# Reusing H1's last row sum in the H0 nodes, with a new steady-state issue order and new placement of the row loads

A Trainium2 kernel in Tile, reviewed for correctness before it was run.

## The reference

~~~python
import numpy as np
def setup_inputs():
    B, S, D, K = 8, 4096, 512, 8
    return {
        "x": np.random.randn(B, S, D).astype(np.float32),
        "kernel": np.random.randn(K, D, D).astype(np.float32),
    }
def reference(x, kernel):
    B, S, D = x.shape
    K = kernel.shape[0]
    out = np.zeros_like(x)
    for k in range(K):
        if k == 0:
            shifted = x
        else:
            shifted = np.concatenate([np.zeros((B, k, D), dtype=np.float32), x[:, :-k, :]], axis=1)
        out += np.matmul(shifted, kernel[k])
    return out.astype(np.float32)
import numpy as _np_drawn
_drawn = setup_inputs
def setup_inputs():
    _np_drawn.random.seed(254267279)
    return _drawn()
~~~

## The kernel before

This version passed the check below.

~~~python
from contextlib import ExitStack
import concourse.bass as bass
import concourse.tile as tile
from concourse import bass_utils, mybir
from concourse._compat import with_exitstack
from concourse.masks import make_identity
LO, HI, MID = 0, 1, 2
H1, H0, MI, PL = 0, 1, 2, 3
LEAF, EARLY = (3, 4), 6
@with_exitstack
def kernel_body(
    ctx: ExitStack,
    tc: tile.TileContext,
    x: bass.AP,
    kernel: bass.AP,
    out: bass.AP,
):
    nc = tc.nc
    B, S, D = x.shape
    K = kernel.shape[0]
    P = 128
    DC = D // P
    RUN = B * S // P
    G = S // RUN
    HEAD, STEP, R = K // 2, 12, 20
    NB = (RUN - HEAD) // STEP
    assert K == 8 and D == 512 and S % RUN == 0 and RUN == HEAD + NB * STEP
    bf = mybir.dt.bfloat16
    f32 = mybir.dt.float32
    ADD = mybir.AluOpType.add
    SUB = mybir.AluOpType.subtract
    MUL = mybir.AluOpType.mult
    PSUM = bass.MemoryType.PSUM
    xr = x.rearrange("b (g t) d -> (b g) t d", t=RUN)
    orr = out.rearrange("b (g t) d -> (b g) t d", t=RUN)
    kr = kernel.rearrange("k (c p) d -> p c k d", p=P)
    wpool = ctx.enter_context(tc.tile_pool(name="w", bufs=1))
    spool = ctx.enter_context(tc.tile_pool(name="s", bufs=1))
    ypool = ctx.enter_context(tc.tile_pool(name="y", bufs=5))
    dpool = ctx.enter_context(tc.tile_pool(name="xd", bufs=RUN // 4 - 3, space=bass.MemoryType.DRAM))
    ppool = ctx.enter_context(tc.tile_pool(name="p", bufs=1, space=PSUM))
    ctx.enter_context(tc.manual_schedule())
    W = {}
    for a in (H1, H0, MI):
        for b_ in (LO, HI, MID):
            for c_ in (LO, HI, MID):
                if a != H0 or b_ == MID or c_ != MID:
                    W[a, b_, c_] = wpool.tile([P, DC, D], bf, name=f"w{a}{b_}{c_}")
    WP = wpool.tile([P, 9 * DC, D], bf, name="w3")
    for i, bc in enumerate(((MID, HI), (MID, LO), (MID, MID), (LO, MID), (HI, MID),
                            (LO, HI), (HI, HI), (LO, LO), (HI, LO))):
        W[(PL, *bc)] = WP[:, DC * i:DC * i + DC]
    WX = wpool.tile([P, 9, D], bf, name="w4")
    W[H0, LO, MID], W[H0, HI, MID] = WX[:, 0:DC], WX[:, DC:2 * DC]
    XR = spool.tile([P, R, D], bf, name="XR")
    Z = spool.tile([P, 11, D], bf, name="Z")
    S = spool.tile([P, 5, D], bf, name="S")
    F = spool.tile([P, 4, D], bf, name="F")
    DT = spool.tile([P, D], f32, name="DT")
    ident = spool.tile([P, P], bf, name="ident")
    def wide(z):
        return z.bitcast(f32).rearrange("p (t b) d -> p t (b d)", b=2)
    H, zero = WP[:, 0:8], DT.bitcast(bf)[:, 0:D]
    xin = {0: W[MI, MID, MID], 4: W[MI, MID, HI], 8: W[MI, MID, LO]}
    last = {}
    def tt(o, a, b, op):
        last["dve"] = nc.vector.tensor_tensor(out=o, in0=a, in1=b, op=op)
    def stt(o, a, by, b, op):
        last["dve"] = nc.vector.scalar_tensor_tensor(out=o, in0=a, scalar=by, in1=b, op0=MUL, op1=op)
    def pair(k):
        return ppool.tile([P, 2, D], f32, name=f"pp{k}")
    def load(o, src):
        return nc.gpsimd.dma_start(out=o, in_=src)
    def rows(o, t, n):
        return load(o, xr[:, t:t + n, :])
    def transpose(t, src):
        o = place(t)
        nc.sync.dma_start_transpose(
            out=XR[:, o:o + 4, :].rearrange("p j (c m) -> p (j c) m", m=P),
            in_=src.rearrange("p j d -> p (j d)"))
    xd = {}
    def load_x(t):
        if t < RUN:
            xd[t] = dpool.tile([P, 4, D], bf, name="xd")
            return rows(xd[t], t, 4)
    def behind(i):
        tc.add_manual_dep(i.ins, last["dve"].ins.name,
                          mybir.DependencyInfo(mybir.DependencyClass.Sync, mybir.DependencyReason.DATA),
                          reason="behind")
    def transpose_x(t):
        if t < RUN:
            transpose(t, xd[t])
    def place(t):
        return (t + 4) % R
    def product(bank, comp, w, start):
        for c in range(DC):
            nc.tensor.matmul(bank, lhsT=comp[:, c * P:(c + 1) * P], rhs=w[:, c, :],
                             start=start and c == 0, stop=c == DC - 1,
                             skip_group_check=True)
    class Node:
        def __init__(self, k, t, a):
            self.k, self.t, self.a = k, t, a
            self.z, self.o = Z, 4 if a in (MI, H0) else 0
            self.leaf = k in LEAF
            self.s = WX[:, 0:5] if k <= EARLY and k % 2 else S
            if k <= EARLY:
                self.A = WX[:, 5 + 2 * (k % 2):7 + 2 * (k % 2)]
            elif self.o:
                self.A = Z[:, 0:2]
            else:
                self.A = Z[:, 9:11]
            self.p = {}
    def zsum(o, t0, t1, n, op):
        done = 0
        while done < n:
            p0, p1 = place(t0 + done), place(t1 + done)
            m = min(n - done, R - p0, R - p1)
            tt(Z[:, o + done:o + done + m], XR[:, p0:p0 + m], XR[:, p1:p1 + m], op)
            done += m
    def node_z(n):
        t = n.t
        if n.a == PL:
            zsum(0, t - 3, t + 1, 7, ADD)
        elif n.a == MI:
            zsum(4, t + 1, t - 3, 7, SUB)
        elif n.a == H1:
            zsum(0, t - 7, t + 1, 7, SUB)
        else:
            zsum(7, t, t + 8, 4, SUB)
    def node_A(n):
        tt(n.A, n.z[:, n.o + 2:n.o + 4], n.z[:, n.o + 3:n.o + 5], ADD)
    def node_s(n):
        tt(n.s, n.z[:, n.o:n.o + 5], n.z[:, n.o + 2:n.o + 7], ADD)
    def node_F(n, b_):
        if not n.leaf:
            s = n.s
            tt(F[:, 2 * b_:2 * b_ + 2], s[:, 2 * b_:2 * b_ + 2], s[:, 2 * b_ + 1:2 * b_ + 3], ADD)
    def comps(n):
        s, a = n.s, n.A
        return (n.z[:, n.o + 3], [a[:, 0], a[:, 1]], [s[:, j] for j in range(5)],
                [F[:, j] for j in range(4)])
    def node_a1(n):
        n.q = pair(3)
        u, a, _, _ = comps(n)
        if n.leaf:
            product(n.q[:, 1], u, W[n.a, MID, MID], True)
            nc.scalar.mul(out=n.q[:, 0], in_=n.q[:, 1], mul=-1.0)
        else:
            product(n.q[:, 1], a[1], W[n.a, MID, HI], True)
            nc.scalar.copy(out=n.q[:, 0], in_=n.q[:, 1])
    def node_a0(n):
        product(n.q[:, 0], comps(n)[1][0], W[n.a, MID, LO], False)
    def node_u(n):
        u, a, _, _ = comps(n)
        if n.leaf:
            product(n.q[:, 1], a[1], W[n.a, MID, HI], False)
        else:
            product(n.q[:, 1], u, W[n.a, MID, MID], False)
    def node_seed(n, b_):
        n.p[b_] = pair((2 * n.k + b_) % 3)
        o, q = (n.p[b_], n.q) if n.leaf else (n.p[b_][:, 1], n.q[:, 1])
        if b_ == LO:
            nc.scalar.copy(out=o, in_=q)
        else:
            nc.scalar.mul(out=o, in_=q, mul=-1.0)
    def node_dts(n):
        if not n.leaf:
            nc.scalar.copy(out=DT, in_=n.q[:, 0])
    def node_v(n, b_):
        if not n.leaf:
            product(n.p[b_][:, 1], comps(n)[2][1 + 2 * b_], W[n.a, b_, MID], False)
    def node_d(n, b_):
        if n.leaf:
            return
        p = n.p[b_]
        if b_ == LO:
            tt(p[:, 0], DT, p[:, 1], SUB)
        else:
            stt(p[:, 0], p[:, 1], -1.0, DT, SUB)
    def node_l(n, b_, j):
        o = n.p[b_][:, j]
        if n.leaf:
            for c_ in (LO, HI):
                product(o, comps(n)[2][2 * b_ + j + c_], W[n.a, b_, c_], False)
        else:
            product(o, comps(n)[3][2 * b_ + j], W[n.a, b_, j], False)
    def store(t, y):
        nc.sync.dma_start(out=orr[:, t:t + 2, :], in_=y)
    cc, dd = {}, {}
    def y_tile():
        return ypool.tile([P, 2, D], f32, name="y")
    def node_e(n, b_):
        p, t = n.p[b_], n.t + 2 * b_
        first = n.k <= 4
        if n.a == PL:
            cc[b_] = y_tile()
            if first:
                nc.scalar.mul(out=cc[b_], in_=p, mul=0.5)
            else:
                nc.scalar.copy(out=cc[b_], in_=p)
                dd[b_] = y_tile()
                nc.scalar.mul(out=dd[b_], in_=cc[b_], mul=-0.5)
        elif n.a == MI:
            if first:
                dd[b_] = y_tile()
                stt(dd[b_], p, -0.5, cc[b_], ADD)
            else:
                stt(dd[b_], p, 0.5, dd[b_], ADD)
        elif n.a == H1:
            y = y_tile()
            tt(y, p, dd[b_], ADD if first else SUB)
            store(t, y)
        elif n.k == len(nodes) - 1 and b_ == HI:
            for j, eng in enumerate((nc.scalar, nc.sync)):
                stt(dd[b_][:, j], dd[b_][:, j], -1.0, p[:, j], SUB)
                eng.dma_start(out=orr[:, t + 8 + j, :], in_=dd[b_][:, j])
        else:
            if first:
                tt(dd[b_], dd[b_], p, SUB)
            else:
                stt(dd[b_], dd[b_], -1.0, p, SUB)
            store(t + 8, dd[b_])
    def middle(n, b_):
        stt(cc[b_], cc[b_], 2.0, dd[b_], SUB)
        store(n.t + 4 + 2 * b_, cc[b_])
    def middle_half(n, b_, j):
        behind(nc.gpsimd.tensor_tensor(out=cc[b_][:, j], in0=cc[b_][:, j], in1=dd[b_][:, j], op=ADD))
        halves[b_] = halves.get(b_, 0) + 1
        if halves[b_] % 2 == 0:
            store(n.t + 4 + 2 * b_, cc[b_])
    halves = {}
    def load_w(tap):
        n = K - 1 - tap
        load(W[n >> 2, n >> 1 & 1, n & 1], kr[:, :, tap, :])
    def terms(a, b_, c_):
        if a == MI and b_ != MID and c_ != MID:
            return W[H0, b_, c_], W[H1, b_, c_]
        if b_ == c_ == MID:
            return W[a, MID, LO], W[a, MID, HI]
        if b_ == MID:
            return W[a, HI, c_], W[a, LO, c_]
        return W[a, b_, LO], W[a, b_, HI]
    def wsum(a, b_, c_):
        p, m = terms(a, b_, c_)
        tt(W[a, b_, c_], p, m, SUB)
    def wminus(a, b_, c_):
        nc.scalar.mul(out=W[a, b_, c_], in_=terms(a, b_, c_)[1], mul=-1.0)
    def wplus(a, b_, c_):
        nc.gpsimd.dma_start(out=W[a, b_, c_], in_=terms(a, b_, c_)[0], accum_op=ADD)
    def plus(*which):
        for b_, c_ in which:
            tt(W[PL, b_, c_], W[H0, b_, c_], W[H1, b_, c_], ADD)
    bank = {}
    def fill(pw):
        for h in range(2):
            nc.tensor.matmul(pw[:, h], lhsT=zero[:, 0:P], rhs=zero, start=True, stop=True)
    def transpose_pe(name, k, src, t0, t1):
        o = pair(k).bitcast(bf).rearrange("p a (b d) -> p (a b) d", b=2)
        for t in range(t0, t1):
            for c in range(DC):
                nc.tensor.transpose(o[:, t - t0, c * P:(c + 1) * P], src[:, t, c * P:(c + 1) * P],
                                    ident)
        bank[name] = o[:, 0:t1 - t0]
    def to(z):
        return z.rearrange("p t (c m) -> p t c m", m=P)[:, :, :, 1:P]
    def prev(z):
        return z.rearrange("p t (c m) -> p t c m", m=P)[:, :, :, 0:P - 1]
    def history(eng, t, name):
        z = XR[:, place(t):place(t) + bank[name].shape[1]]
        eng(out=to(z), in_=prev(bank[name]))
        nc.vector.memset(z[:, :, 0:D:G], 0.0)
    def here(eng, t, name, a, b):
        eng(out=XR[:, place(t) + a:place(t) + b], in_=bank[name][:, a:b])
    def load_xin(t, a=0, b=4):
        rows(xin[t][:, a:b], t + a, b - a)
    XF = wide(WP[:, 8:16])
    def cast(eng, a, b):
        eng(out=xin[0][:, a:b], in_=XF[:, a:b])
    def direct(tap, t):
        n = K - 1 - tap
        product(pd[t // 2][:, t % 2], XR[:, place(t - tap)], W[n >> 2, n >> 1 & 1, n & 1], tap == 0)
    def direct_out(b_):
        y = y_tile()
        nc.scalar.copy(out=y, in_=pd[b_])
        store(2 * b_, y)
    def z_rows(n, a, b):
        zsum(a, n.t - 3 + a, n.t + 1 + a, b - a, ADD)
    def s_rows(n, a, b):
        tt(n.s[:, a:b], Z[:, a:b], Z[:, a + 2:b + 2], ADD)
    nodes = [None] + [Node(1 + 4 * k + i, HEAD + STEP * k, a) for k in range(NB)
                      for i, a in enumerate((PL, MI, H1, H0))]
    ORDER = """
        d1.1 a0.2 s.2 e0.1 z.3 F0.2 A.3 u.2 l10.1 l11.1 ga0.2 x16.0 x20.1 dt.2 e1.1 s0.2 s1.2 v0.2 v1.2 r1.6
        d0.2 F1.2 d1.2 a1.3 l01.2 a0.3 s.3 z.4 u.3 dt.3 s0.3 l00.2 gb0.2 v0.3 e0.2 l10.2 d0.3 s1.3 F0.3
        l11.2 v1.3 F1.3 l01.3 A.4 s.4 ga1.2 gb1.2 a1.4 l00.3 e1.2 d1.3 e0.3 u.4 a0.4 s1.4 l10.3 z.5 r2.2
        l11.3 s0.4 v0.4 dt.4 v1.4 A.5 a1.5 F0.4 d0.4 r0.2 F1.4 d1.4 l00.4 s.5 e1.3 l01.4 e0.4 a0.5 u.5 s0.5
        z.6 l10.4 s1.5 l11.4 v0.5 F0.5 A.6 v1.5 dt.5 d0.5 a1.6 e1.4 l01.5 x12.4 l00.5 F1.5
    """.split()
    def rows_ahead(n, i):
        d = load_x(n.t + 3 * STEP + 4 * i)
        if d:
            behind(d)
    ACTS = {
        "z": node_z, "s": node_s, "A": node_A, "a1": node_a1, "a0": node_a0, "u": node_u,
        "F0": lambda n: node_F(n, 0), "F1": lambda n: node_F(n, 1),
        "s0": lambda n: node_seed(n, 0), "s1": lambda n: node_seed(n, 1), "dt": node_dts,
        "v0": lambda n: node_v(n, 0), "v1": lambda n: node_v(n, 1),
        "d0": lambda n: node_d(n, 0), "d1": lambda n: node_d(n, 1),
        "l00": lambda n: node_l(n, 0, LO), "l01": lambda n: node_l(n, 0, HI),
        "l10": lambda n: node_l(n, 1, LO), "l11": lambda n: node_l(n, 1, HI),
        "e0": lambda n: node_e(n, 0), "e1": lambda n: node_e(n, 1),
        "g0": lambda n: middle(n, 0), "g1": lambda n: middle(n, 1),
        "ga0": lambda n: middle_half(n, 0, 0), "gb0": lambda n: middle_half(n, 0, 1),
        "ga1": lambda n: middle_half(n, 1, 0), "gb1": lambda n: middle_half(n, 1, 1),
        "x12": lambda n: transpose_x(n.t + 12), "x16": lambda n: transpose_x(n.t + 16),
        "x20": lambda n: transpose_x(n.t + 20),
        "r0": lambda n: rows_ahead(n, 0), "r1": lambda n: rows_ahead(n, 1), "r2": lambda n: rows_ahead(n, 2),
        "wl": lambda n: wsum(H0, LO, MID), "wh": lambda n: wsum(H0, HI, MID),
    }
    AHEAD = {"F0": 1, "s": 1, "z": 2, "A": 2, "a0": 1, "u": 1, "a1": 2, "b1": 1, "s0": 1, "s1": 1,
             "dt": 1, "v0": 1, "v1": 1, "d0": 1, "d1": 1}
    done = set()
    def do(name, k):
        if k < len(nodes) and (name, k) not in done:
            done.add((name, k))
            ACTS[name](nodes[k])
    def go(k, name):
        do("a1" if name == "b1" else name, k + AHEAD.get(name, 0))
    pd = {0: pair(0), 1: pair(1)}
    nc.vector.memset(zero, 0.0)
    nc.sync.dma_start(out=XF, in_=xr[:, 0:4, :])
    cast(nc.vector.tensor_copy, 2, 4)
    make_identity(nc, ident)
    for k in range(7):
        fill(pair(2 + k % 2))
    rows(H[:, 4:8], RUN - 4, 4)
    cast(nc.scalar.copy, 0, 2)
    transpose_pe("x0", 2, xin[0], 0, 4)
    load_w(0)
    load_w(4)
    fill(pair(3))
    fill(pair(3))
    here(nc.scalar.copy, 0, "x0", 0, 2)
    transpose_pe("h4", 3, H, 4, 8)
    here(nc.scalar.copy, 0, "x0", 2, 4)
    fill(pair(2))
    history(nc.scalar.copy, -4, "h4")
    direct(0, 1)
    go(3, "v0")
    go(2, "d1")
    direct(0, 0)
    direct(0, 2)
    direct(0, 3)
    direct(4, 2)
    fill(pair(2))
    load_w(1)
    direct(4, 0)
    direct(1, 1)
    direct(1, 3)
    wsum(MI, HI, HI)
    direct(1, 0)
    load_w(5)
    plus((HI, HI))
    wsum(H1, HI, MID)
    direct(4, 1)
    load_w(3)
    plus((HI, LO))
    direct(5, 1)
    go(3, "d1")
    direct(4, 3)
    wsum(MI, HI, LO)
    direct(5, 3)
    wsum(H0, MID, LO)
    load_w(7)
    wsum(PL, HI, MID)
    direct(5, 2)
    wsum(MI, HI, MID)
    direct(3, 1)
    plus((LO, LO))
    wsum(PL, MID, LO)
    direct(3, 2)
    direct(3, 3)
    rows(H[:, 1:4], RUN - 7, 3)
    direct(7, 3)
    transpose_pe("h3", 2, H, 1, 4)
    direct(1, 2)
    load_w(6)
    wsum(MI, LO, LO)
    history(nc.scalar.copy, -7, "h3")
    direct(3, 0)
    wsum(H1, MID, LO)
    direct(7, 1)
    direct(6, 1)
    direct(7, 2)
    load_w(2)
    load_xin(4)
    load_xin(8, 0, 2)
    direct(6, 0)
    wsum(H1, MID, HI)
    go(3, "F0")
    wsum(H1, MID, MID)
    direct(7, 0)
    direct(5, 0)
    plus((LO, HI))
    wsum(PL, MID, HI)
    wsum(PL, LO, MID)
    go(2, "v1")
    wsum(MI, LO, HI)
    direct(2, 1)
    transpose_pe("x4", 3, xin[4], 0, 4)
    go(3, "d0")
    load_xin(8, 2, 4)
    direct(2, 0)
    here(nc.scalar.copy, 4, "x4", 2, 4)
    load_x(12)
    here(nc.scalar.copy, 4, "x4", 0, 2)
    transpose_x(12)
    wsum(PL, MID, MID)
    transpose_pe("x8", 2, xin[8], 0, 2)
    transpose_pe("x9", 2, xin[8], 2, 4)
    here(nc.scalar.copy, 8, "x8", 0, 2)
    wsum(MI, MID, HI)
    here(nc.scalar.copy, 10, "x9", 0, 2)
    load_x(16)
    fill(pair(3))
    z_rows(nodes[1], 0, 5)
    direct(6, 3)
    direct(2, 3)
    direct(6, 2)
    node_A(nodes[1])
    node_a1(nodes[1])
    direct(2, 2)
    go(3, "F1")
    z_rows(nodes[1], 5, 7)
    direct_out(0)
    s_rows(nodes[1], 0, 3)
    fill(pair(2))
    node_u(nodes[1])
    node_seed(nodes[1], 0)
    s_rows(nodes[1], 3, 5)
    node_seed(nodes[1], 1)
    node_a0(nodes[1])
    node_v(nodes[1], 0)
    node_dts(nodes[1])
    node_z(nodes[2])
    go(3, "v1")
    node_v(nodes[1], 1)
    node_F(nodes[1], 0)
    direct_out(1)
    node_A(nodes[2])
    node_d(nodes[1], 0)
    go(2, "v0")
    node_a1(nodes[2])
    wsum(MI, MID, LO)
    wsum(MI, MID, MID)
    load_x(20)
    go(1, "l00")
    node_d(nodes[1], 1)
    go(1, "l01")
    go(1, "e0")
    go(1, "u")
    go(1, "F1")
    go(1, "s")
    go(1, "s0")
    go(1, "a0")
    go(1, "z")
    wsum(MI, LO, MID)
    go(1, "l11")
    go(1, "s1")
    go(1, "v1")
    go(4, "F1")
    go(1, "A")
    go(1, "l10")
    go(1, "dt")
    go(1, "e1")
    go(1, "d1")
    go(1, "a1")
    go(1, "v0")
    go(1, "F0")
    go(2, "a0")
    go(1, "d0")
    go(2, "F1")
    go(2, "u")
    go(2, "l00")
    go(2, "s")
    wsum(H0, MID, HI)
    go(2, "l10")
    go(2, "l01")
    go(2, "s0")
    go(2, "e0")
    go(2, "dt")
    wsum(H0, MID, MID)
    go(2, "s1")
    go(2, "l11")
    load_x(24)
    go(2, "z")
    go(3, "s")
    go(2, "A")
    go(3, "l01")
    go(3, "l10")
    do("x12", 1)
    do("x16", 1)
    go(2, "e1")
    go(3, "g0")
    go(3, "dt")
    load_x(28)
    go(2, "a1")
    go(3, "z")
    go(3, "l00")
    go(3, "a0")
    go(3, "u")
    go(3, "l11")
    go(2, "d0")
    go(3, "e0")
    go(3, "A")
    go(3, "e1")
    go(3, "s0")
    do("x20", 1)
    go(2, "F0")
    load_x(32)
    go(4, "l01")
    for t in range(36, 52, 4):
        load_x(t)
    go(4, "l00")
    go(3, "s1")
    go(4, "b1")
    wsum(H1, LO, MID)
    go(4, "s")
    go(4, "F0")
    go(4, "l11")
    go(4, "a0")
    go(4, "e0")
    go(4, "u")
    go(4, "l10")
    go(4, "dt")
    go(4, "s1")
    go(4, "z")
    go(4, "A")
    go(4, "g1")
    do("r1", 7)
    go(4, "s0")
    go(4, "v0")
    go(4, "d0")
    go(4, "v1")
    go(4, "e1")
    go(4, "a1")
    go(4, "d1")
    done |= {("r0", 3), ("r1", 3), ("r2", 3)}
    done |= {(name, k) for name in ("ga0", "gb0", "ga1", "gb1") for k in (1, 2, 3, 4)}
    done |= {(name, k) for name in ("F0", "F1", "dt", "v0", "v1", "d0", "d1") for k in LEAF}
    LATE = {(0, "d1.4"): [("wl", 8)], (0, "z.6"): [("wh", 8)]}
    for m in range(NB):
        for token in ORDER:
            name, i = token.split(".")
            do(name, 4 * m + int(i) + 1)
            for late in LATE.get((m, token), ()):
                do(*late)
_INS = ['x', 'kernel']
_OUTS = [((8, 4096, 512), 'float32')]
def kernel(**inputs):
    import numpy as _np
    import concourse.bacc as _bacc
    import concourse.tile as _tile
    from concourse import mybir as _mybir
    from concourse.bass_utils import run_bass_kernel_spmd as _run
    nc = _bacc.Bacc("TRN2", target_bir_lowering=False, num_devices=1)
    arrays, args = {}, []
    for name in _INS:
        a = _np.ascontiguousarray(inputs[name])
        if a.dtype.kind in "iu":
            a = a.astype(_np.int64)
        arrays[f"in_{name}_dram"] = a
        args.append(nc.dram_tensor(f"in_{name}_dram", a.shape, _mybir.dt.from_np(a.dtype), kind="ExternalInput").ap())
    for i, (shape, dtype) in enumerate(_OUTS):
        dt = _mybir.dt.from_np(_np.dtype(dtype))
        args.append(nc.dram_tensor(f"out_{i}_dram", shape, dt, kind="ExternalOutput").ap())
    with _tile.TileContext(nc) as tc:
        kernel_body(tc, *args)
    r = _run(nc, [arrays], core_ids=[0])
    got = tuple(r.results[0][f"out_{i}_dram"] for i in range(len(_OUTS)))
    return got[0]
~~~

## The change

The first of an H0 node's five row sums equals the last one its H1 neighbour already left in `S[:, 4]`. The change therefore computes only four sums for non-leaf H0 nodes and maps the rows through `comps` and `node_F`. The hand-written `ORDER` is replaced by one that starts each trip with the tail of the current PL node, to keep the engines better overlapped. The loads of later rows move to match, with a few issued from the setup code or through `LATE`.

~~~diff
--- before.py
+++ after.py
@@ -101,8 +101,9 @@
         def __init__(self, k, t, a):
             self.k, self.t, self.a = k, t, a
             self.z, self.o = Z, 4 if a in (MI, H0) else 0
             self.leaf = k in LEAF
+            self.shares = a == H0 and not self.leaf
             self.s = WX[:, 0:5] if k <= EARLY and k % 2 else S
             if k <= EARLY:
                 self.A = WX[:, 5 + 2 * (k % 2):7 + 2 * (k % 2)]
             elif self.o:
@@ -129,17 +130,26 @@
             zsum(7, t, t + 8, 4, SUB)
     def node_A(n):
         tt(n.A, n.z[:, n.o + 2:n.o + 4], n.z[:, n.o + 3:n.o + 5], ADD)
     def node_s(n):
-        tt(n.s, n.z[:, n.o:n.o + 5], n.z[:, n.o + 2:n.o + 7], ADD)
+        if n.shares:
+            tt(n.s[:, 0:4], n.z[:, n.o + 1:n.o + 5], n.z[:, n.o + 3:n.o + 7], ADD)
+        else:
+            tt(n.s, n.z[:, n.o:n.o + 5], n.z[:, n.o + 2:n.o + 7], ADD)
     def node_F(n, b_):
-        if not n.leaf:
-            s = n.s
-            tt(F[:, 2 * b_:2 * b_ + 2], s[:, 2 * b_:2 * b_ + 2], s[:, 2 * b_ + 1:2 * b_ + 3], ADD)
+        if n.leaf:
+            return
+        s, f = n.s, F[:, 2 * b_:2 * b_ + 2]
+        if not n.shares:
+            tt(f, s[:, 2 * b_:2 * b_ + 2], s[:, 2 * b_ + 1:2 * b_ + 3], ADD)
+        elif b_ == LO:
+            tt(f, s[:, 0:1].to_broadcast([P, 2, D]), s[:, 1:5:3], ADD)
+        else:
+            tt(f, s[:, 1:3], s[:, 2:4], ADD)
     def comps(n):
         s, a = n.s, n.A
-        return (n.z[:, n.o + 3], [a[:, 0], a[:, 1]], [s[:, j] for j in range(5)],
-                [F[:, j] for j in range(4)])
+        si, fi = ((4, 0, 1, 2, 3), (1, 0, 2, 3)) if n.shares else (range(5), range(4))
+        return (n.z[:, n.o + 3], [a[:, 0], a[:, 1]], [s[:, j] for j in si], [F[:, j] for j in fi])
     def node_a1(n):
         n.q = pair(3)
         u, a, _, _ = comps(n)
         if n.leaf:
@@ -289,13 +299,13 @@
         tt(n.s[:, a:b], Z[:, a:b], Z[:, a + 2:b + 2], ADD)
     nodes = [None] + [Node(1 + 4 * k + i, HEAD + STEP * k, a) for k in range(NB)
                       for i, a in enumerate((PL, MI, H1, H0))]
     ORDER = """
-        d1.1 a0.2 s.2 e0.1 z.3 F0.2 A.3 u.2 l10.1 l11.1 ga0.2 x16.0 x20.1 dt.2 e1.1 s0.2 s1.2 v0.2 v1.2 r1.6
-        d0.2 F1.2 d1.2 a1.3 l01.2 a0.3 s.3 z.4 u.3 dt.3 s0.3 l00.2 gb0.2 v0.3 e0.2 l10.2 d0.3 s1.3 F0.3
-        l11.2 v1.3 F1.3 l01.3 A.4 s.4 ga1.2 gb1.2 a1.4 l00.3 e1.2 d1.3 e0.3 u.4 a0.4 s1.4 l10.3 z.5 r2.2
-        l11.3 s0.4 v0.4 dt.4 v1.4 A.5 a1.5 F0.4 d0.4 r0.2 F1.4 d1.4 l00.4 s.5 e1.3 l01.4 e0.4 a0.5 u.5 s0.5
-        z.6 l10.4 s1.5 l11.4 v0.5 F0.5 A.6 v1.5 dt.5 d0.5 a1.6 e1.4 l01.5 x12.4 l00.5 F1.5
+        l11.0 e0.0 s0.1 z.2 F0.1 A.2 s1.1 x12.0 dt.1 v0.1 v1.1 e1.0 a1.2 d0.1 l00.1 x16.0 l01.1 a0.2 F1.1
+        d1.1 u.2 l10.1 s0.2 s.2 l11.1 e0.1 z.3 F0.2 A.3 s1.2 F1.2 gb0.2 v0.2 dt.2 a1.3 v1.2 d0.2 l01.2 l00.2
+        e1.1 s.3 ga0.2 d1.2 a0.3 u.3 e0.2 l10.2 dt.3 l11.2 r0.6 s1.3 z.4 s0.3 r1.6 v0.3 F0.3 v1.3 F1.3 A.4
+        d0.3 s.4 gb1.2 a1.4 ga1.2 l01.3 d1.3 l00.3 e1.2 a0.4 u.4 s0.4 e0.3 l11.3 l10.3 z.5 v0.4 r2.6 s1.4
+        A.5 dt.4 v1.4 F0.4 d0.4 F1.4 a1.5 l00.4 d1.4 l01.4 a0.5 s.5 e1.3 u.5 l10.4 x20.1
     """.split()
     def rows_ahead(n, i):
         d = load_x(n.t + 3 * STEP + 4 * i)
         if d:
@@ -523,8 +533,9 @@
         load_x(t)
     go(4, "l00")
     go(3, "s1")
     go(4, "b1")
+    do("r0", 7)
     wsum(H1, LO, MID)
     go(4, "s")
     go(4, "F0")
     go(4, "l11")
@@ -536,9 +547,8 @@
     go(4, "s1")
     go(4, "z")
     go(4, "A")
     go(4, "g1")
-    do("r1", 7)
     go(4, "s0")
     go(4, "v0")
     go(4, "d0")
     go(4, "v1")
@@ -547,13 +557,14 @@
     go(4, "d1")
     done |= {("r0", 3), ("r1", 3), ("r2", 3)}
     done |= {(name, k) for name in ("ga0", "gb0", "ga1", "gb1") for k in (1, 2, 3, 4)}
     done |= {(name, k) for name in ("F0", "F1", "dt", "v0", "v1", "d0", "d1") for k in LEAF}
-    LATE = {(0, "d1.4"): [("wl", 8)], (0, "z.6"): [("wh", 8)]}
+    LATE = {(0, "d1.4"): [("wl", 8)], (0, "z.6"): [("wh", 8)], (1, "A.2"): [("r1", 7)], (1, "A.3"): [("r2", 7)]}
     for m in range(NB):
         for token in ORDER:
             name, i = token.split(".")
-            do(name, 4 * m + int(i) + 1)
+            if m or name[0] != "r":
+                do(name, 4 * m + int(i) + 1)
             for late in LATE.get((m, token), ()):
                 do(*late)
 _INS = ['x', 'kernel']
 _OUTS = [((8, 4096, 512), 'float32')]
~~~

## The check

The check is the build for the chip, then a run in the instruction-level simulator with its race detector on. The run must end, and the outputs must be finite and agree with the reference within bounds. The ways it can end:

A. it passes
B. a data race: two accesses to the same memory (SBUF, PSUM or DRAM) that nothing orders, a PSUM bank conflict among them
C. a semaphore race: a wait that different increments can meet, or an increment or clear that is not ordered with a wait and can change what the wait sees
D. deadlock or hang: instructions wait on each other for ever, whether the build finds the cycle, the simulator stops, or the run times out
E. NaN or inf turns up in an output or on the way
F. wrong values: finite, but they differ from the reference by more than the check allows
G. a read of memory that was never written or still holds another tile's data, or an access out of bounds
H. the build refuses the kernel: no space, an operand or instruction that the hardware rules do not allow, or a check of the builder such as low-precision accumulation
I. the chip stops the program with an error

## The review, before the run

**Shared sums.** H1 writes `Z[0..6] = X[t-7+i]-X[t+1+i]`, and H0 continues the same series in `Z[7..10]`. H0's s_0 = Z[4]+Z[6] is therefore H1's `S[4]`. The new `tt(n.s[:, 0:4], ...)` puts s_1..s_4 in rows 0..3, and `si = (4, 0, 1, 2, 3)` matches. For LO, `s[:, 0:1].to_broadcast` plus `s[:, 1:5:3]` gives F[0] = s_1+s_2 and F[1] = s_1+s_0, and `fi = (1, 0, 2, 3)` swaps them back. HI is right. The first sharing node is 8; nodes 7 and 8 both use `S`. Leaf node 4 is excluded. Safe.

**PSUM slots.**
- `pair(3)`: for every node, a0, u, s0, s1 and dt precede the next a1 (`v0.2 dt.2 a1.3`; `s1.3 z.4 s0.3` before `a1.4`; `dt.4` before `a1.5`).
- `pair((2k+b)%3)`: s0.k needs e1.(k-2) and s1.k needs e0.(k-1). `e0.0` before `s1.1`, `e1.0` before `s0.2`, `e1.2` before `s0.4` and `e0.3` before `s1.4` all hold.
- v comes before d, and d before both l's of its half, on every node. Full-bank writes keep the accumulate bits set, as before.

**SBUF reuse.**
- `DT`: d0 and d1 precede the next dt.
- `F`: both l's of a half precede that half's next F.
- `S`: v0, v1, F0 and F1 precede the next s.
- `Z` and the A rows inside it: a1 and a0 precede the overwriting z, for example `a0.3` before `z.4`. `s.3` comes before `z.4` and `A.4`.
- `y`: at most four tiles live of five. The gpsimd halves fall after MI's e and before H0's e.

**Ring and loads.** `x12.0`, `x16.0` and `x20.1` load t+12, t+16 and t+20, each after the last reader of the rows it replaces. Trip 0's `x20.1` only rewrites rows 24..27 with the same data. Loads 52, 56 and 60 come from `do("r0", 7)` and the two new `LATE` entries. Trips m ≥ 1 load 52+12m, 56+12m and 60+12m through `r*.6`, so every `xd[t]` exists before its transpose.

**Least trusted place: `LATE`.** It is keyed on literal tokens of `ORDER`, and one kept entry is `(0, "z.6"): [("wh", 8)]`. The old order contained `z.6`. The new one has only `z.2`, `z.3`, `z.4` and `z.5`, so `LATE.get((m, token), ())` never returns that entry.

Nothing else runs `wh`: no `go`, no `do`, and no direct `wsum(H0, HI, MID)`. The other deferred weight, `wl` on `(0, "d1.4")`, still fires.

`W[H0, HI, MID]` is `WX[:, 4:8]`. During the early nodes these rows are scratch: row 4 is node 5's `s[4]`, rows 5 and 6 are node 6's A, and row 7 is node 5's first A row. All are written, in the same tile and finite, so the simulator sees no NaN and no stale-tile read. The missing write also creates no race.

From node 8 on, `node_v(n, 1)` of every H0 node multiplies s_3 by these activation sums instead of `W[H0,HI,LO]-W[H0,HI,HI]`. The result enters `p[:, 1]`, is copied with a sign into `p[:, 0]` by `node_d`, and reaches `dd[1]` with weight one.

s_3 has deviation about 2. The wrong weights have about 2, against the intended 1.4. The error deviation is about 2·√6·√512 ≈ 111, against an output deviation of √(8·512) = 64. It hits rows t+10 and t+11 of blocks 1 to 20, 40 of the 256 rows in each partition's run. No tolerance hides that.

**Remaining doubt.** The builder could object to the uneven stepped slice `1:5:3` or the zero-step operand. Both describe ordinary access patterns.

Chances: A 3%, B 2%, C 1%, D 3%, E 1%, F 86%, G 1%, H 3%, I 0%.
Forecast: F

## The result

The version gave wrong values.

~~~text
output 0 (8, 4096, 512): relative error 6.848e-01 (under 2e-2 is asked for); farthest at (2, 1974, 496): -604.437744140625 for -16.9622745513916
~~~

## The repair

A later version passed the same check. Against the failing version:

~~~diff
--- before.py
+++ after.py
@@ -458,11 +458,11 @@
     node_F(nodes[1], 0)
     direct_out(1)
     node_A(nodes[2])
+    wsum(MI, MID, LO)
+    wsum(MI, MID, MID)
     node_d(nodes[1], 0)
     go(2, "v0")
     node_a1(nodes[2])
-    wsum(MI, MID, LO)
-    wsum(MI, MID, MID)
     load_x(20)
     go(1, "l00")
     node_d(nodes[1], 1)
@@ -488,6 +488,7 @@
     go(1, "v0")
     go(1, "F0")
     go(2, "a0")
+    wsum(H1, LO, MID)
     go(1, "d0")
     go(2, "F1")
     go(2, "u")
@@ -535,10 +536,10 @@
     go(3, "s1")
     go(4, "b1")
     do("r0", 7)
-    wsum(H1, LO, MID)
     go(4, "s")
     go(4, "F0")
     go(4, "l11")
+    do("r1", 7)
     go(4, "a0")
     go(4, "e0")
     go(4, "u")
@@ -558,14 +559,15 @@
     done |= {("r0", 3), ("r1", 3), ("r2", 3)}
     done |= {(name, k) for name in ("ga0", "gb0", "ga1", "gb1") for k in (1, 2, 3, 4)}
     done |= {(name, k) for name in ("F0", "F1", "dt", "v0", "v1", "d0", "d1") for k in LEAF}
-    LATE = {(0, "d1.4"): [("wl", 8)], (0, "z.6"): [("wh", 8)], (1, "A.2"): [("r1", 7)], (1, "A.3"): [("r2", 7)]}
+    LATE = {(0, "d1.4"): [("wl", 8)], (1, "A.2"): [("wh", 8)], (1, "u.2"): [("r2", 7)]}
     for m in range(NB):
         for token in ORDER:
             name, i = token.split(".")
             if m or name[0] != "r":
                 do(name, 4 * m + int(i) + 1)
-            for late in LATE.get((m, token), ()):
+            for late in LATE.pop((m, token), ()):
                 do(*late)
+    assert not LATE
 _INS = ['x', 'kernel']
 _OUTS = [((8, 4096, 512), 'float32')]
 def kernel(**inputs):
~~~

## Which parts matter

Each of these was run through the same check:

- the repair without its part at lines 464 to 465 (from `wsum(MI, MID, LO)`) of the failing version: passed the check
- the repair without its part at lines 538 to 538 (from `wsum(H1, LO, MID)`) of the failing version: passed the check
- only the part of the repair at lines 464 to 465 (from `wsum(MI, MID, LO)`) of the failing version: gave wrong values ("output 0 (8, 4096, 512): relative error 1.055e+00 (under 2e-2 is asked for); farthest at (1, 2183, 394): 668.847412109375 for 6.246535301208496")
- only the part of the repair at lines 538 to 538 (from `wsum(H1, LO, MID)`) of the failing version: was refused by the build ("  line 587, in kernel: with _tile.TileContext(nc) as tc:")
- the repair without its part at lines 461 to 461 (from `node_d(nodes[1], 0)`) of the failing version: gave wrong values ("output 0 (8, 4096, 512): relative error 7.846e-01 (under 2e-2 is asked for); farthest at (0, 2256, 110): -183.3887176513672 for 71.7266845703125")
- the repair without its part at lines 491 to 491 (from `go(1, "d0")`) of the failing version: was refused by the build ("  line 589, in kernel: with _tile.TileContext(nc) as tc:")

## Why

The fault is a deferred instruction that lost its trigger.

`LATE` is keyed on literal tokens of `ORDER`. The entry `(0, "z.6"): [("wh", 8)]` was kept, while the new `ORDER` holds only `z.2`, `z.3`, `z.4` and `z.5`. `LATE.get((m, token), ())` therefore never returns it. `"wh"` is the only caller of `wsum(H0, HI, MID)`, so `W[H0, HI, MID]`, which is `WX[:, DC:2 * DC]`, rows 4 to 7 of `WX`, is never formed.

Those rows hold scratch instead. By the `Node` constructor, row 4 is node 5's `s[4]`, rows 5 and 6 are node 6's `A`, and row 7 is the first row of node 5's `A`. All of it is finite and belongs to the same tile as the weights.

The first reader is node 8, whose `node_v(n, 1)` multiplies s_3 by `W[n.a, b_, MID]`. Node 4 is a leaf and skips `node_v`. The error E of that product (what is computed less what was intended) enters `p[:, 1]`, and `node_d` puts -E into `p[:, 0]`. `node_e` then stores the tile at `t + 8` with `t = n.t + 2 * b_`, that is, rows `n.t + 10` and `n.t + 11`.

The message agrees with this in place and in size.

- Place: 1974 mod 256 is 182. Rows `n.t + 10` are 14 + 12k, and 182 = 14 + 12·14, which is block 14, node 60.
- Size: `NB` is 21, and blocks 1 to 20 are affected, 40 of 256 rows. E has deviation about 2·√6·√512 ≈ 111, against 64 for the output. Taken as a ratio of norms, 111/64·√(40/256) ≈ 0.685, and the tool reports 6.848e-01. The definition of the tool's measure is not shown.

In the repair, the changed `LATE` dictionary removes the fault. `(1, "A.2"): [("wh", 8)]` names a token that exists, and in trip 1 it precedes `v1.3`, which is node 8's. It also follows the last readers of the scratch, since `a0.5` (node 6's `a0`) and node 5's `F1.4` run in trip 0. This is a cure. `LATE.pop` with `assert not LATE` adds a guard: an unmatched key now stops the build.

The other parts are scheduling. The repair passes without its removal at 464 to 465, and in another run without that at 538; the same sums are then simply formed twice. The failing results of the halved moves come from making a sum vanish:

- Without the insertion at 461, the two `MI` sums are formed nowhere, and values are wrong. With only the removal at 464 to 465 the same holds, and `wh` is still lost as well.
- Without the insertion at 491, or with only the removal at 538, `wsum(H1, LO, MID)` is formed nowhere, and the build refuses the kernel.

That refusal is a useful contrast, though its printed line does not name the reason. `W[H1, LO, MID]` is a tile of its own with no other writer, while the unformed `H0` weight lies in a tile that scratch had filled.

`A.2` now serves `wh`, `do("r1", 7)` moved to the setup and `r2` to `u.2`. Nothing shows the old load places to be faulty.

No run isolates the `LATE` entry, and no run keeps the sums at their old places with only `LATE` corrected. Those places are unchanged from the kernel that passed, so a smaller repair should be to change that one key to a token after `a0.5` of trip 0 and before `v1.3` of trip 1 that no other entry of `LATE` uses, since a repeated key in the dictionary would drop the other entry (not run).

## On a chip

The chip would give wrong results too: no instruction in the program writes these weights, so the same leftover sums would be multiplied, and nothing in the kernel would raise an error. This rests on the code; no chip run is shown.

## The review in hindsight

The review was right, in the letter and in the cause. The deciding step was to check each key of `LATE` against the tokens of the new `ORDER`: "The new one has only `z.2`, `z.3`, `z.4` and `z.5`", followed by the search for any other caller of `wh`.

It then asked what the rows would hold instead, and found written, finite scratch in the same tile. That excluded NaN and a stale-tile refusal and left wrong values. Its numbers, deviation 111 on "40 of the 256 rows", give a norm ratio of about 0.685, which is what the tool reported. The farthest element also lies in a row that it named.

Its treatment of the shared sums as safe also held: the repair leaves those lines untouched and passes.

## What to carry to other kernels

When a hand-written issue order is replaced, look up every key of every side table that hangs work on its tokens, and confirm that each deferred write still runs before its first reader and after the last reader of whatever its memory held before. A lookup with an empty default drops such work silently; popping the entries and asserting that none remain turns the loss into a build failure. A missing write to memory that also served as scratch need not be caught as uninitialised, so for aliased buffers name the write that the first real reader depends on.
